# A change to a kernel

A Trainium2 kernel in raw Bass. Each change is traced through the code before it is run; then its result is given, and at the end why.

## The inputs

From the reference program:

~~~python
D_MODEL = 2048
BATCH = 1
SEQ = 512
DEPTH = 1
CHUNK = 64
D_MIX = D_MODEL
ATTN_WIDTH = D_MIX // 2
SSD_WIDTH = D_MIX - ATTN_WIDTH
ATTN_HEAD_DIM = 128
ATTN_Q_HEADS = ATTN_WIDTH // ATTN_HEAD_DIM
ATTN_KV_HEADS = 2
ROPE_THETA = 500000.0
ROPE_PARTIAL_DIV = 4
IDX_HEADS = 16
IDX_HEAD_DIM = 64
IDX_TOPK_MAX = 256
Q_BLOCK = 128
SSD_HEAD_DIM = 64
SSD_HEADS = SSD_WIDTH // SSD_HEAD_DIM
SSD_GROUPS = 4
SSD_HEADS_PER_GROUP = SSD_HEADS // SSD_GROUPS
SSD_STATE = 128
SSD_CONV = 4
SSD_CHUNK = CHUNK
SSD_XBC_WIDTH = SSD_WIDTH + 2 * SSD_GROUPS * SSD_STATE
DEEPNORM_ALPHA = (2.0 * DEPTH) ** 0.25
DEEPNORM_BETA = (8.0 * DEPTH) ** -0.25
LN_EPS = 1e-5
RMS_EPS = 1e-5
IN_WIDTHS = (
    ATTN_Q_HEADS * ATTN_HEAD_DIM,
    ATTN_KV_HEADS * ATTN_HEAD_DIM,
    ATTN_KV_HEADS * ATTN_HEAD_DIM,
    ATTN_WIDTH,
    IDX_HEADS * IDX_HEAD_DIM,
    IDX_HEAD_DIM,
    IDX_HEADS,
    SSD_WIDTH,
    SSD_XBC_WIDTH,
    SSD_HEADS,
)
IN_TOTAL = sum(IN_WIDTHS)
VALUE_COL = 2
def setup_inputs(seed=0):
    out = dict(first_inputs(seed))
    for name, value in second_inputs(seed + 1).items():
        if name != "x":
            out[name + "_2"] = value
    return out
def setup_inputs(seed=0):
    import zlib
    import numpy as np
    out = dict(_drawn_inputs(seed))
    spreads = {}
    factors = {'conv_b': 7.585,
     'ln_b': 3.834,
     'norm1_g_2': 5.291,
     'gm_norm_g_2': 8.0,
     'gm_bs_2': 4.269,
     'q_norm_g_2': 8.0,
     'k_norm_g_2': 8.0,
     'out_norm_g_2': 6.091,
     'norm2_g_2': 4.954,
     'b_group_2': 8.0,
     'b_route_2': 8.0}
    for name, (base, spread) in spreads.items():
        noise = np.random.default_rng([zlib.crc32(name.encode()), seed]).standard_normal(out[name].shape)
        drawn = base * np.exp(spread * noise) if base else spread * noise
        out[name] = __import__('jax').numpy.asarray(drawn.astype(out[name].dtype))
    for name, factor in factors.items():
        out[name] = (out[name] * factor).astype(out[name].dtype)
    return out
~~~

## The kernel

This version passes the check below. Parts that the changes do not touch are left out, as marked.

~~~python
import concourse.bass as bass
from concourse import mybir
from contextlib import ExitStack
import numpy as np
F32 = mybir.dt.float32
I32 = mybir.dt.int32
ALU = mybir.AluOpType
ACT = mybir.ActivationFunctionType
AX = mybir.AxisListType
P = 128
S = 512
D = 2048
TT = S // P
# ... lines 14 to 28 left out
def host_constants():
# ... lines 30 to 40 left out
    parts = {
# ... lines 42 to 46 left out
        "neg_ones": -np.ones((P, P)),
        "ones": np.ones((P, P)),
# ... lines 49 to 66 left out
CONST, COLS = host_constants()
# ... lines 68 to 82 left out
def program(nc, a, out):
    ctx = ExitStack()
    with ctx:
# ... lines 86 to 99 left out
        C = {k: cst[:, i:j] for k, (i, j) in COLS.items()}
        ident = C["ident"]
# ... lines 102 to 122 left out
        after = RA[:, 9216:9344]
# ... lines 124 to 145 left out
        T2 = RA[:, 4096:6144].rearrange("p (t e) -> p t e", t=TT)
        V2 = RA[:, 6144:8192].rearrange("p (t e) -> p t e", t=TT)
        SQ = RA[:, 8192:10240].rearrange("p (t e) -> p t e", t=TT)
# ... lines 149 to 206 left out
        nm = sb("nm", [P, 2, 4])
        sm = sb("sm", [P, 2, 4])
        rc = sb("rc", [P, 2, 4])
# ... lines 210 to 270 left out
        chunks += [("qi", w_in, C_QI + 512 * i, 512, 16, True) for i in range(2)]
        chunks += [("q", w_in, C_Q + 512 * i, 512, 16, True) for i in range(2)]
        chunks += [("kv", w_in, C_K, 512, 16, True)]
        chunks += [("za", w_in, C_ZA + 512 * i, 512, 16, False) for i in range(2)]
        chunks += [("out", w_out, 512 * i, 512, 16, True) for i in range(4)]
        chunks += [(k, w_in2, c, 512, 16, True) for k, c in (("q2", 1024), ("k2", 1536), ("v2", 2048), ("va", 512), ("ua", 0))]
        chunks += [("out2", w_out2, 512 * i, 512, 8, True) for i in range(4)]
        first = {}
        for n, ch in enumerate(chunks):
            first.setdefault(ch[0], n)
        loads, load_of = [], {}
        landed = [0, 0, 0, 0]
        for c, ch in enumerate(chunks):
            for q in range(ch[4] // 4):
                n = len(loads)
                landed[n % 4] += 32 if ch[0] == "small" else 16
                load_of[c, q] = (n % 4, landed[n % 4])
                loads.append((c, q))
        use, times = {}, [0] * 8
        def plan(key, b):
            use[key] = (b, times[b])
            times[b] += 1
        aux = [0]
        def plan_aux(key):
            plan(key, 4 + aux[0] % 4)
            aux[0] += 1
        def posts(c):
            kind = chunks[c][0]
            i = c - first[kind]
            if kind == "xbc":
                return [("T", c, j) for j in range(4)] if i < 3 else []
            if kind in ("q", "qi", "q2", "k2"):
                return [("T", c, j) for j in range(4)]
            return []
        MODSUM_AT = {(2, 10): 0, (5, 2): 1, (9, 4): 2, (13, 4): 3, (15, 4): 4}
        MODSUM = {18: 5}
# ... lines 307 to 313 stand in the diff
        FRONT_AT = {at_step(SSD_FIRST + 2 * i): i for i in range(16)}
        BACK_AT = {at_step(SSD_FIRST + 2 + 2 * i): i for i in range(16)}
        GATED_AT = (first["qi"] + 1, 1)
        STAGES = [list(range(0, 18)), list(range(18, 27))]
        IX_AT = first["q"]
# ... lines 319 to 324 stand in the diff
        HALVES = [(g, i, hh) for g in range(KVH) for i in range(TT) for hh in range(2)]
        LOGITS_AT, TURN_AT, PV_AT = {}, {}, {}
        t = 4
        for u, (g, i, hh) in enumerate(HALVES):
            LOGITS_AT[t] = u
            for f in range(i // 2 + 1):
                TURN_AT[t + 2 + f] = (u, f)
            PV_AT[t + 3 + i // 2] = u
# ... lines 333 to 339 stand in the diff
        LAST2 = first["out2"] + 3
        ATT_MODSTEPS = [1, 3, 5, 7, 9, 11, 13, 15, 21, 23, 25, 27, 29, 31]
        for kt in range(KD):
            plan_aux(("xT", kt))
        plan_aux("pack")
        def plan_inside(c):
            for kt in range(KD):
                if (c, kt) in MODSUM_AT:
# ... lines 348 to 353 stand in the diff
                    plan_aux(("IX", i, hd))
                if (c, kt) == KI_AT:
                    plan_aux(("T", first["small"], 0))
                if (c, kt) == CUM_AT:
                    plan_aux("cum")
                if (c, kt) in FRONT_AT:
                    i = FRONT_AT[c, kt]
                    plan(("G", i), 6 + i % 2)
                    plan(("AC", i), 4)
                if (c, kt) in BACK_AT:
                    i = BACK_AT[c, kt]
                    plan(("Y", i), 5)
                    if i < 12:
                        plan(("ST", i), 6 + i % 2)
                if (c, kt) == GATED_AT:
                    for ct in range(8):
                        plan_aux(("ZT", ct))
                if (c, kt) == KV_AT:
                    for j in range(KVH):
                        plan_aux(("T", first["kv"], j))
                t = KD * (c - SB_AT) + kt
                if t in SUMS_AT:
                    plan(("O", SUMS_AT[t]), 7)
                if t in SCORES_AT:
                    for j in range(3):
                        plan(("Z", SCORES_AT[t], j), 4 + j)
                if t in HEAD_AT:
                    plan(("yT", HEAD_AT[t]), 7)
                if t == SPATIAL_AT:
                    for tt in range(TT):
                        plan(("SPG", tt), 4 + tt)
                if (c, kt) == GATED2_AT:
                    for g in range(4):
                        plan(("yT", 4 + g), 4 + g)
                if (c, kt) == FOLD_AT:
                    plan("fold", 4)
                for k in TURN_ROWS_AT.get((c, kt), ()):
                    plan(("hR", k), 4 + k % 3)
                t = KD * (c - ZA_AT) + kt
                if t in PV_AT:
                    plan(("PV", PV_AT[t]), 7)
                if t in TURN_AT:
                    plan(("PT", *TURN_AT[t]), 6)
                if t in LOGITS_AT:
                    for r in range(2):
                        plan(("S", LOGITS_AT[t], r), 4 + r)
        for n, stage in enumerate(STAGES):
            for c in stage:
                for j in range(4):
                    plan(("P", c, j), j)
# ... lines 404 to 410 stand in the diff
                plan_aux(k)
            if n == 0:
                for tt in range(TT):
                    for q in range(4):
                        plan_aux(("hT", tt, q))
                plan_aux("wsT")
            if n == 1:
                plan("LT", 7)
                for tt in range(TT):
                    for q in range(2):
                        plan(("hS", tt, q), 4 + (2 * tt + q) % 3)
                for x in range(2):
                    plan(("LTT", x), 4 + x)
                plan("rank", 6)
                plan("slots", 4)
        bank_full = [sem(f"bank_full{i}") for i in range(8)]
        bank_free = [sem(f"bank_free{i}") for i in range(8)]
        def filled(eng, key):
            b, n = use[key]
            eng.wait_ge(bank_full[b], n + 1)
            return ps[b]
        def freed(key):
            b, n = use[key]
            return bank_free[b], n + 1
        small_landed = sem("small_landed")
        x_landed = sem("x_landed")
        slot_free = sem("slot_free")
        w_landed = [sem(f"w_landed{i}") for i in range(4)]
        mod_landed = [sem("mod_landed0"), sem("mod_landed1")]
        mod_used = sem("mod_used")
        mod_ready = sem("mod_ready")
        xT_dve, xT_act = sem("xT_dve"), sem("xT_act")
        SMALL = []
        N_SMALL = 23
        LAST_OUT, FIRST_IN = first["out"] + 3, first["q2"]
# ... lines 446 to 451 left out
        def _(sp):
# ... lines 453 to 487 left out
            for c, q in loads:
# ... lines 489 to 502 left out
                if (c, q) == (first["out2"] + 1, 1):
                    filled(sp, ("P", first["ua"], 3))
                    expert_piece(0)
                    expert_piece(1)
                if (c, q) == (first["out2"] + 2, 1):
# ... lines 508 to 623 left out
        def _(pe):
# ... lines 625 to 660 left out
            def logits(u):
                g, i, hh = HALVES[u]
                nk = (i + 1) * P
                if u == 0:
                    for j in range(KVH):
                        pe.wait_ge(*freed(("T", first["kv"], j)))
# ... lines 667 to 685 left out
            def scores(h):
                if h == 0:
                    for jj in range(4):
                        pe.wait_ge(*freed(("T", first["q2"], jj)))
                        pe.wait_ge(*freed(("T", first["k2"], jj)))
# ... lines 691 to 696 left out
            def log_a(h):
                pe.wait_ge(sem("fail_ready"), h + 1)
                for j in (0, 1, 3, 2):
                    bk = zbank(h, j)
                    n = S - P * j
                    for jj in range(j, 4):
                        nc.tensor.matmul(bk[:, (jj - j) * P:n], C["neg_from"] if jj == j else C["neg_ones"], tri(SPall, jj),
                                         start=False, stop=False, skip_group_check=True)
                    ins = nc.tensor.matmul(bk[:, 0:P], ident, C["not_before"], start=False, stop=True, skip_group_check=True)
                    ins.then_inc(sem("log_a_ready"), 1)
            def values(h):
                pe.wait_ge(sem("a_ready"), h + 1)
                bk = claim(("O", h))
                for i in range(TT):
                    for j in range(i + 1):
                        ins = nc.tensor.matmul(bk[:, i * P:(i + 1) * P], tri(ATall, j)[:, (i - j) * P:(i - j + 1) * P], V2[:, j, h * P:(h + 1) * P],
                                               start=j == 0, stop=j == i)
                full(ins, ("O", h))
            def spatial():
                pe.wait_ge(sem("va_ready"), 1)
                for tt in range(TT):
                    bk = claim(("SPG", tt))
                    for g in range(4):
                        ins = nc.tensor.matmul(bk[:, g * P:(g + 1) * P], WS[:, g, :], VA[:, tt, g * P:(g + 1) * P], start=True, stop=True)
                    full(ins, ("SPG", tt))
            def beside(c, kt):
                t = KD * (c - SB_AT) + kt
                if t in SUMS_AT:
                    values(SUMS_AT[t])
                if t in SCORES_AT:
                    scores(SCORES_AT[t])
                if t in LOGA_AT:
                    log_a(LOGA_AT[t])
                if t in HEAD_AT:
                    h = HEAD_AT[t]
                    pe.wait_ge(sem("head_ready"), h + 1)
                    transposes(("yT", h), [Y[:, tt, 512 + h * P:512 + (h + 1) * P] for tt in range(TT)])
                if t == SPATIAL_AT:
                    spatial()
                if (c, kt) == GATED2_AT:
                    pe.wait_ge(sem("spatial_ready"), 1)
                    for g in range(4):
                        transposes(("yT", 4 + g), [Y[:, tt, g * P:(g + 1) * P] for tt in range(TT)])
                if (c, kt) == FOLD_AT:
                    bk = claim("fold")
                    pe.wait_ge(sem("shift_folded"), 1)
                    full(nc.tensor.matmul(bk[:, 0:36], C["ones"], wsh, start=True, stop=True), "fold")
                for k in TURN_ROWS_AT.get((c, kt), ()):
                    pe.wait_ge(sem("part_ready"), 8)
                    transposes(("hR", k), [Hh[:, tt, 0, k, :] for tt in range(TT)])
                if (c, kt) in MODSUM_AT:
# ... lines 748 to 753 stand in the diff
                    pe.wait_ge(sem("ki_ready"), 1)
                    transposes(("T", first["small"], 0), [TK[:, tt, :] for tt in range(TT)])
                if (c, kt) == CUM_AT:
                    step_sums()
                if (c, kt) in FRONT_AT:
                    ssd_front(FRONT_AT[c, kt])
                if (c, kt) in BACK_AT:
                    ssd_back(BACK_AT[c, kt])
                if (c, kt) == GATED_AT:
                    for ct in range(8):
                        pe.wait_ge(sem("gated_ready"), 4)
                        transposes(("ZT", ct), [Z[:, tt, ct * P:(ct + 1) * P] for tt in range(TT)])
                if (c, kt) == KV_AT:
                    pe.wait_ge(sem("rope_ready"), first["kv"] - first["qi"] + 1)
                    for j in range(KVH):
                        transposes(("T", first["kv"], j), [T[:, tt, j * P:(j + 1) * P] for tt in range(TT)])
                t = KD * (c - ZA_AT) + kt
                if t in PV_AT:
                    values_of(PV_AT[t])
                if t in TURN_AT:
                    turn_probs(*TURN_AT[t])
                if t in LOGITS_AT:
                    logits(LOGITS_AT[t])
            def project(c):
                kind, w, col, width, kk, token_major = chunks[c]
                act = {"out": M, "out2": yT}.get(kind, X)
                banks = []
                for kt in range(kk):
                    ka = (kt + 8) % KD if kind == "out" else kt
                    if kind == "out" and kt == 8:
                        pe.wait_ge(sem("attended"), 8)
                    if c == first["out2"]:
                        pe.wait_ge(*freed(("yT", kt)))
                    s, count = load_of[c, kt // 4]
# ... lines 788 to 868 left out
            def mod_sum(v):
                bk = claim(("mod", v))
                pe.wait_ge(mod_ready, v + 1)
                for n in range(4):
                    rhs = macc_halves[:, :, 256 * n:256 * n + 256] if v in (3, 4) else macc[:, 512 * n:512 * n + 512]
                    ins = nc.tensor.matmul(bk[32 * n:32 * n + 32, :], C["ones"][:, 0:32], rhs, start=True, stop=True)
                full(ins, ("mod", v))
            def post(c):
                kind = chunks[c][0]
                i = c - first[kind]
                for key in posts(c):
                    j = key[2]
                    if kind == "xbc":
                        pe.wait_ge(sem("silu_done"), 4 * i + j + 1)
                        src = SL[:, j, :] if i < 2 else bfm[:, j, :]
                        transposes(key, [src[:, tt * P:(tt + 1) * P] for tt in range(TT)])
                    elif kind in ("q2", "k2"):
                        pe.wait_ge(sem("norm_ready"), 2 if kind == "k2" else 1)
                        transposes(key, [T2[:, tt, j * P:(j + 1) * P] for tt in range(TT)])
                    else:
                        pe.wait_ge(sem("rope_ready"), c - first["qi"] + 1)
                        transposes(key, [T[:, tt, j * P:(j + 1) * P] for tt in range(TT)])
            def index_scores(part):
                pe.wait_ge(sem("index_turned"), 1)
                for m in part:
                    hd, i = IX[m]
                    bk = claim(("IX", i, hd))
                    lo, nk = 64 * (hd % 2), (i + 1) * P
                    full(nc.tensor.matmul(bk[:, 0:nk], qiT[lo:lo + 64, hd // 2, i * P:nk], kiT[lo:lo + 64, 0:nk], start=True, stop=True),
                         ("IX", i, hd))
            def step_sums():
                bk = claim("cum")
                pe.wait_ge(sem("dtA_ready"), 1)
                flat = dtA[:, :, :].rearrange("p t h -> p (t h)")
                nc.tensor.matmul(bk[:, 0:64], C["upto"], flat, start=True, stop=True)
                full(nc.tensor.matmul(bk[:, 64:128], C["ones"], flat, start=True, stop=True), "cum")
            def stage(n):
                for c in STAGES[n]:
                    if c == LAST_OUT:
                        project_tiles(c, {2: (0,), 3: (1, 2)})
                    elif c == LAST2:
                        project_tiles(c, {})
                    elif c == FIRST_IN:
                        project_tiles(c, {0: (3,)})
                        pe.wait_ge(sem("late_landed"), 32)
                        transposes("wsT", [WS[:, g, :] for g in range(4)])
                    else:
                        project(c)
                    if c == 0:
                        pe.wait_ge(small_landed, 16 * N_SMALL)
# ... lines 919 to 925 stand in the diff
                transposes(("xT", kt), [Hx[:, tt, kt, :] for tt in range(TT)])
            pe.wait_ge(sem("ident_landed"), 16)
            pe.wait_ge(x_landed, 16 * TT)
            for kt in range(4):
                turn_x(kt)
            stage(0)
            stage(1)
            turn_rows(3)
            route_rows(2)
            route_rows(3)
            pe.wait_ge(sem("logits_act"), 1)
            pe.wait_ge(sem("logits_dve"), 1)
            for x in range(2):
                bk = claim(("LTT", x))
                rows = slice(64 * x, 64 * x + 36)
                for tt in range(TT):
                    ins = nc.tensor.transpose(bk[:, tt * 36:(tt + 1) * 36], LTs[rows, tt * P:(tt + 1) * P], ident[rows, rows])
                full(ins, ("LTT", x))
            bk = claim("rank")
            pe.wait_ge(sem("choice_ready"), 1)
            nc.tensor.matmul(bk[:, 0:P], C["before"], EM.rearrange("p t e -> p (t e)"), start=True, stop=False, skip_group_check=True)
            for s in range(TT):
                ins = nc.tensor.matmul(bk[:, (s + 1) * NE:P + NE].rearrange("p (t e) -> p t e", e=NE), C["ones"],
                                       EM[:, s, :].unsqueeze(1).to_broadcast([P, TT - s, NE]), start=False, stop=s == TT - 1, skip_group_check=True)
            full(ins, "rank")
            bk = claim("slots")
            pe.wait_ge(sem("onehots_ready"), 1)
            for m in range(8):
                ins = nc.tensor.matmul(bk[:, 0:NCOL], OS[:, m, :], BV[:, m, :], start=m == 0, stop=m == 7)
            full(ins, "slots")
            pe.wait_ge(sem("tables_ready"), 1)
            def turn(w, landed, taken):
                pe.wait_ge(sem(f"xg_landed{w}"), landed)
                if taken is not None:
                    pe.wait_ge(sem("t_taken"), taken)
# ... lines 961 to 1021 left out
        def _(act):
            st = Steps(act, sem("act_done"))
            def fn(dst, src, func, s=None, v=None, **kw):
                st.do(nc.scalar.activation(dst, src, func, **kw), s, v)
            for tt in range(TT):
                act.dma_start(H[:, tt, :], a["x"][0, tt * P:(tt + 1) * P, :]).then_inc(x_landed, 16)
            for kt in range(1, KD, 2):
                bk = filled(act, ("xT", kt))
                fn(X[:, kt, :], bk[:, :], ACT.Copy, *freed(("xT", kt)))
            act.wait_ge(small_landed, 16 * N_SMALL)
            fn(csil[:, :], ccol[:, :], ACT.Silu, sem("csil_ready"))
            def take_post(c):
                kind = chunks[c][0]
                i = c - first[kind]
                for key in posts(c):
                    j = key[2]
                    bk = filled(act, key)
                    if kind == "xbc":
                        src = bk[:, :].rearrange("p (t e) -> p t e", t=TT)
                        dst = xs[:, :, (4 * i + j) * P:(4 * i + j + 1) * P] if i < 2 else btm[:, :, j * P:(j + 1) * P]
                        fn(dst, src, ACT.Copy, *freed(key))
                    elif kind == "q":
                        fn(qT[:, 4 * i + j, :], bk[:, :], ACT.Copy, *freed(key))
                    elif kind == "qi":
                        fn(qiT[:, 4 * i + j, :], bk[:, :], ACT.Copy, *freed(key))
                    elif kind == "q2":
                        fn(qT2[:, j, :], bk[:, :], ACT.Copy, *freed(key), scale=pack[:, 102:103])
                    elif kind == "k2":
                        fn(kT2[:, j, :], bk[:, :], ACT.Copy, *freed(key), scale=pack[:, 97:98])
            def work(c):
                kind = chunks[c][0]
                i = c - first[kind]
                for j in range(4):
                    key = ("P", c, j)
                    if kind == "xbc":
                        if j == 0 and c > 0:
                            take_post(c - 1)
                        act.wait_ge(sem("conv_done"), 4 * i + j + 1)
                        dst = SL[:, j, :] if i < 2 else (bfm if i == 2 else cfm)[:, j, :]
                        fn(dst, CV[:, j % 2, :], ACT.Silu, sem("silu_done"))
                    elif kind == "z":
                        fn(Z[:, j, i * 512:(i + 1) * 512], filled(act, key)[:, :], ACT.Silu, *freed(key))
                    elif kind == "small":
                        fn(SM[:, j, :], filled(act, key)[:, 0:96], ACT.Copy, *freed(key))
                    elif kind in ("q", "kv", "qi"):
                        bk = filled(act, key)
                        if kind == "kv":
                            fn(V[:, j, :], bk[:, 256:512], ACT.Copy)
                        fn(T[:, j, :], bk[:, :], ACT.Copy, *freed(key))
                    elif kind == "za":
                        if i:
                            act.wait_ge(sem("attended"), j + 1)
                        fn(ZA[j], filled(act, key)[:, :], ACT.Silu, *freed(key))
# ... lines 1075 to 1083 stand in the diff
                                fn(XP[:, k, :], filled(act, ("hR", k))[:, :], ACT.Copy, *freed(("hR", k)))
                        square_part(i, j)
                    elif kind == "v2":
                        fn(V2[:, j, :], filled(act, key)[:, :], ACT.Copy, *freed(key))
                if kind in ("small", "q", "kv", "qi", "va", "q2", "k2", "ua"):
                    st.settle()
                    act.sem_inc(sem("copied"), 1)
                if kind in ("q2", "k2"):
                    act.wait_ge(sem("mean_ready"), ("q2", "k2").index(kind) + 1)
                    fn(rs[:, 0:16], rs[:, 0:16], ACT.Sqrt, sem("root_ready"))
            def square_part(i, j):
                act.wait_ge(sem("part_ready"), 4 * i + j + 1)
                fn(junk, H[:, j, i * 512:(i + 1) * 512], ACT.Square, accum_out=ss[:, 4 * j + i:4 * j + i + 1])
                st.settle()
                act.sem_inc(sem("part_squared"), 1)
            def take_rows(tt):
                key = ("hS", tt, 0)
                bk = filled(act, key)
                if tt >= 2:
                    act.wait_ge(sem("rows_routed"), tt - 1)
                fn(XS[tt % 2][:, 0:4, :], bk[:, :].rearrange("p (j t) -> p j t", j=4), ACT.Copy, *freed(key))
            def store_row(tt):
                act.dma_start(xn2_d[tt * P:(tt + 1) * P, :], XNs[tt]).then_inc(sem("xn_stored"), 16)
            def root_row(tt):
                act.wait_ge(sem("row_mean"), tt + 1)
                fn(rs[:, 16 + tt:17 + tt], rs[:, 16 + tt:17 + tt], ACT.Sqrt, sem("row_root"))
            def scale_row(tt):
                if tt == 2:
                    act.wait_ge(sem("first_routed"), 1)
                act.wait_ge(sem("row_root"), tt + 1)
                fn(XNs[tt], H[:, tt, :], ACT.Copy, scale=rs[:, 16 + tt:17 + tt])
                st.settle()
                store_row(tt)
            def last_rows():
                square_part(3, 0)
# ... lines 1119 to 1132 left out
                fn(LTs[0:36, :], filled(act, "LT")[0:36, :], ACT.Copy, sem("logits_act"))
                act.wait_ge(sem("row_scaled"), 1)
                store_row(3)
                for u in range(2):
                    fn(xg[u], C["ones"][:, 0:1].to_broadcast([P, 1024]), ACT.Copy, sem("xg_zero"), scale=0.0)
# ... lines 1138 to 1153 left out
            def steps_upto(i):
# ... lines 1155 to 1157 left out
                for r in range(SR):
                    h = 4 * g + r
                    fn(Mt[i % 3][:, r, :], C["upto"], ACT.Copy, scale=dtA[:, c, h:h + 1])
                st.settle()
                act.sem_inc(sem("steps_ready"), 1)
            def squares(i):
                c, g = divmod(i, SG)
                act.wait_ge(sem("gate_done"), c + 1)
                fn(sqj, Z[:, c, g * 256:(g + 1) * 256], ACT.Square, accum_out=ss[:, i:i + 1])
                st.settle()
                act.sem_inc(sem("ms_summed"), 1)
            def ssd_first():
                key = ("T", first["small"], 0)
                fn(kiT, filled(act, key)[:, :], ACT.Copy, *freed(key))
# ... lines 1172 to 1182 left out
            def take_gated():
                for ct in range(8):
                    fn(M[:, 8 + ct, :], filled(act, ("ZT", ct))[:, :], ACT.Copy, *freed(("ZT", ct)), scale=pack[:, 80 + ct:81 + ct])
            def take_keys():
                for j in range(KVH):
                    key = ("T", first["kv"], j)
                    fn(kT[:, j, :], filled(act, key)[:, :], ACT.Copy, *freed(key))
            def take_probs(u, f):
# ... lines 1191 to 1196 left out
                fn(PT[u % 2][:, 2 * f:2 * f + n, :], bk[:, 0:256 * n].rearrange("p (k n) -> p k n", k=n), ACT.Copy, *freed(key))
            def exps(u):
# ... lines 1199 to 1201 left out
                for r in range(2):
                    p = Pb[u % 2][:, r, 0:nk]
                    fn(p, p, ACT.Exp, bias=nm[:, u % 2, r:r + 1], accum_out=sm[:, u % 2, r:r + 1])
# ... lines 1205 to 1221 left out
                    fn(tri(ATall, j), src, ACT.Exp, *(freed(("Z", h, (0, 1, 2, 1)[j])) if j != 1 else (None, None)))
                act.wait_ge(*freed(("Z", h, 2)))
                act.sem_inc(sem("a_ready"), 1)
            def head_root(h):
                act.wait_ge(sem("head_mean"), h + 1)
                fn(rs[:, 16 + 4 * h:20 + 4 * h], rs[:, 16 + 4 * h:20 + 4 * h], ACT.Sqrt, sem("head_root"))
            def take_head(h):
                key = ("yT", h)
                ct = (h + 4) % 8
                fn(yT[:, h, :], filled(act, key)[:, :], ACT.Copy, *freed(key), scale=pack[:, 88 + ct:89 + ct])
            def va_root():
                act.wait_ge(sem("mean_ready"), 3)
                fn(rs[:, 0:16], rs[:, 0:16], ACT.Sqrt, sem("root_ready"))
            def store_gates():
                act.wait_ge(sem("mod_out"), 6)
                for n, v in enumerate((2, 5)):
                    act.dma_start(gates_d[n].rearrange("(p k) -> p k", k=KD), MV[:, v, :]).then_inc(sem("gate_stored"), 16)
            def gated2():
                act.wait_ge(sem("mean_ready"), 4)
                fn(rs[:, 0:16], rs[:, 0:16], ACT.Sqrt, sem("root_ready"))
                for g in range(4):
                    take_head(4 + g)
                for half in range(2):
                    act.dma_start(gate2[64 * half:64 * half + 64, :], gates_d[1, 1024 * half:1024 * half + 1024].partition_broadcast(64)).then_inc(sem("gate2_landed"), 16)
            def stage(n):
                for c in STAGES[n]:
                    if c == LAST2:
                        last_rows()
                        continue
                    if c == SB_AT:
                        store_gates()
                        soften(0)
                        weigh(0)
                        soften(1)
                        head_root(0)
# ... lines 1257 to 1264 stand in the diff
                        continue
                    if c == SB_AT + 1:
                        soften(3)
                        head_root(2)
                        take_head(2)
                        weigh(3)
                        act.wait_ge(sem("gate_stored"), 32)
                        act.dma_start(gate, bcast_row(gates_d[0])).then_inc(sem("gate_landed"), 16)
                        head_root(3)
                        take_head(3)
                        work(c)
                        gated2()
                        continue
                    if chunks[c][0] == "xbc":
                        for j in range(4):
                            key = ("P", c, j)
                            fn(RAW[:, j, :], filled(act, key)[:, :], ACT.Copy, *freed(key))
                    if c == Z_AT:
                        ssd_first()
                    for kt in range(KD):
                        if (c, kt) in FRONT_AT:
                            i = FRONT_AT[c, kt]
                            decays(i)
                            if i + 2 < 16:
                                steps_upto(i + 2)
                    if c == Z_AT + 2:
                        ssd_last()
                    if c == GATED_AT[0]:
                        take_gated()
                    for kt in range(KD):
                        t = KD * (c - ZA_AT) + kt
                        if (c, kt) == KV_AT:
                            take_keys()
                        if t in TURN_AT:
# ... lines 1299 to 1304 stand in the diff
                        index_relu(c)
                    if c > STAGES[n][0] and chunks[c][0] != "xbc":
                        take_post(c - 1)
                    if c == IX_AT:
                        st.settle()
                        act.sem_inc(sem("index_turned"), 1)
                        index_relu(c)
                    work(c)
                    if chunks[c][0] == "small":
                        act.wait_ge(sem("dt_in"), 1)
                        fn(dna[:, :, :], dna[:, :, :], ACT.Exp)
                        fn(ea[:, :], alog[:, :], ACT.Exp)
                        st.settle()
                        fn(dna[:, :, :], dna[:, :, :], ACT.Ln, sem("dt_log"), bias=1.0)
                take_post(STAGES[n][-1])
            stage(0)
            act.wait_ge(sem("attended"), 8)
            act.dma_start(lng, bcast_row(a["ln_g"][0])).then_inc(sem("ln_landed"), 16)
            act.dma_start(lnb, bcast_row(a["ln_b"][0])).then_inc(sem("ln_landed"), 16)
            def standard_row(tt):
                act.wait_ge(sem("var_ready"), tt + 1)
                fn(rs[:, tt:tt + 1], rs[:, tt:tt + 1], ACT.Sqrt, sem("var_root"))
                act.wait_ge(sem("shift_ready"), tt + 1)
                fn(H[:, tt, :], H[:, tt, :], ACT.Identity, sem("standard_row"), scale=rs[:, tt:tt + 1], bias=mv[:, tt, 0:1])
            def square_row(tt):
                if tt == 3:
                    for q in range(4):
                        filled(act, ("hT", 0, q))
                act.wait_ge(sem("h_rows"), tt + 1)
                fn(XR[tt], H[:, tt, :], ACT.Square, sem("squares_done"), accum_out=ss[:, tt:tt + 1])
            def normal_row(tt):
                act.wait_ge(sem("msq_ready"), tt + 1)
                fn(ss[:, 8 + tt:9 + tt], rs[:, 4 + tt:5 + tt], ACT.Sqrt)
                st.settle()
                fn(XR[tt], H[:, tt, :], ACT.Copy, sem("xn_tile"), scale=ss[:, 8 + tt:9 + tt])
# ... lines 1340 to 1358 left out
            stage(1)
# ... lines 1360 to 1363 left out
            def copy_gu(u):
                nc.scalar.activation(GUs[u], ps[2][:, 0:256], ACT.Copy).then_inc(sem("gu_copied"), 1)
            def silu_gate(u):
                nc.scalar.activation(SGt[u], ps[3][:, 0:256].rearrange("p (m x s) -> p m x s", m=2, x=2)[:, :, 0, :], ACT.Silu).then_inc(sem("silu_gate"), 1)
# ... lines 1368 to 1391 left out
        def _(dve):
# ... lines 1393 to 1422 left out
            def mod_take(vec):
                key = ("mod", vec)
                bk = filled(dve, key)
                if vec in (3, 4):
                    shape = "p (h b j) -> p h b j"
                    own = per(C["own32"].unsqueeze(1).to_broadcast([P, 2, 32]), [P, 2, 32, 8])
# ... lines 1429 to 1432 left out
                else:
                    modm = macc[:, 0:S].rearrange("p (b k) -> p b k", k=KD)
                    tt_(modm, bk[:, :].rearrange("p (b k) -> p b k", k=KD), per(C["own32"], [P, 32, KD]), ALU.mult, *freed(key))
# ... lines 1436 to 1442 left out
            def time_steps():
                ts(after, C["upto"], -1.0, 1.0, ALU.mult, ALU.add)
# ... lines 1445 to 1471 left out
            def choose():
                ts(BIAS[0], C["late_chunk"], NEG, None, ALU.mult)
# ... lines 1474 to 1478 left out
                for i in range(1, TT):
                    diag = BIAS[i][:, i * P:(i + 1) * P]
                    step(i, v.scalar_tensor_tensor(out=diag, in0=C["late_chunk"], scalar=OUT_OF_REACH, in1=diag, op0=ALU.mult, op1=ALU.add))
# ... lines 1482 to 1516 left out
            def out_last(c):
# ... lines 1518 to 1540 left out
                tt_(WS[:, :, :], bk[:, :].rearrange("p (g t) -> p g t", g=4), C["upto"].unsqueeze(1).to_broadcast([P, 4, P]), ALU.mult, *freed("wsT"))
# ... lines 1542 to 1549 left out
            def rotate(view, cos, sin, heads, half):
                for tt in range(TT):
# ... lines 1552 to 1555 left out
                    co = C[cos][:, tt * 2 * half:(tt + 1) * 2 * half].unsqueeze(1).to_broadcast([P, heads, 2 * half])
                    si = C[sin][:, tt * 2 * half:(tt + 1) * 2 * half].unsqueeze(1).to_broadcast([P, heads, 2 * half])
# ... lines 1558 to 1567 left out
            def work(c):
                kind = chunks[c][0]
                i = c - first[kind]
# ... lines 1571 to 1593 left out
                elif kind in ("q", "kv", "qi"):
                    dve.wait_ge(sem("copied"), c - first["qi"] + 2)
# ... lines 1596 to 1611 left out
                elif kind in ("q2", "k2"):
                    n = ("q2", "k2").index(kind)
                    dve.wait_ge(sem("copied"), 7 + n)
                    sq = SQ[:, :, :].rearrange("p t (h d) -> p (t h) d", d=P)
# ... lines 1616 to 1619 left out
                    x = T2[:, :, :].rearrange("p t (h d) -> p (t h) d", d=P)
# ... lines 1621 to 1631 left out
            def add_part(c, tt):
                key = ("P", c, tt)
                cols = slice((c - first["out2"]) * 512, (c - first["out2"] + 1) * 512)
# ... lines 1635 to 1676 left out
            def middle(i):
                dve.wait_ge(sem("diff_exp"), i + 1)
                bk = filled(dve, ("G", i))
                tt_(Gm, bk[:, 0:P], C["upto"], ALU.mult, *freed(("G", i)))
# ... lines 1681 to 1721 left out
            def logits(u):
# ... lines 1723 to 1733 left out
                ts(nm[:, u % 2, 0:2], mx[:, u % 2, 0:2], -1.0, None, ALU.mult, s=sem("max_ready"))
            def normalise(u):
                nk = (HALVES[u][1] + 1) * P
                dve.wait_ge(sem("exp_done"), u + 1)
                st.do(v.reciprocal(rc[:, u % 2, 0:2], sm[:, u % 2, 0:2]))
                st.settle()
                p = Pb[u % 2][:, :, 0:nk]
                tt_(p, p, per(rc[:, u % 2, 0:2], [P, 2, nk]), ALU.mult, sem("probs_ready"))
# ... lines 1742 to 1752 left out
            def attend(t):
                if t in LOGITS_AT:
                    logits(LOGITS_AT[t])
                if t - 1 in LOGITS_AT:
                    normalise(LOGITS_AT[t - 1])
# ... lines 1758 to 1776 left out
            def softplus(h):
# ... lines 1778 to 1780 left out
                for j in range(4):
                    part = tri(SPall, j)[:, 0:P]
                    tt_(part, part, C["before"], ALU.mult)
# ... lines 1784 to 1800 left out
            def va_mean():
                dve.wait_ge(sem("copied"), 9)
                tt_(SQ, VA, VA, ALU.mult)
                st.settle()
                st.do(v.tensor_reduce(ss[:, 0:16], SQ[:, :, :].rearrange("p t (h d) -> p (t h) d", d=P), AX.X, ALU.add))
# ... lines 1806 to 1813 left out
            def gate_spatial():
# ... lines 1815 to 1825 left out
                tt_(SQ, ya, ya, ALU.mult)
                st.settle()
                st.do(v.tensor_reduce(ss[:, 0:16], SQ[:, :, :].rearrange("p t (h d) -> p (t h) d", d=P), AX.X, ALU.add))
# ... lines 1829 to 1836 left out
            def stage(n):
                for c in STAGES[n]:
# ... lines 1839 to 1885 left out
                    if c == IX_AT:
# ... lines 1887 to 1891 left out
                    else:
                        work(c)
                    if chunks[c][0] == "small":
                        time_steps()
                    if c == IX_AT:
                        choose()
            stage(0)
            stage(1)
# ... lines 1900 to 1914 left out
            def first_of(onehot, scratch_max, width):
                rank = C["rank4" if width == 4 else "rank8"].unsqueeze(1).to_broadcast([P, TT, width])
# ... lines 1917 to 1950 left out
            tt_(prod, E12, C["block_no"][:, 0:NE].unsqueeze(1).unsqueeze(1).to_broadcast([P, 2, TT, NE]), ALU.mult)
# ... lines 1952 to 1957 left out
            tt_(cnt, per(bk[:, P:P + NE], [P, NE, 7]), C["thresholds"][:, 1:8].unsqueeze(1).to_broadcast([P, NE, 7]), ALU.is_gt, *freed("rank"))
# ... lines 1959 to 1963 left out
            tt_(passed, per(rank_[:, :], [P, 8, 7]), C["thresholds"][:, 1:8].unsqueeze(1).to_broadcast([P, 8, 7]), ALU.is_ge)
            st.do(v.tensor_tensor_scan(bend[:, :], C["ones"][:, 0:NE], nbk[:, :], 0.0, ALU.mult, ALU.add))
# ... lines 1966 to 1970 left out
            stt(nbk[:, :], nbk[:, :], NE - 1.0, C["block_no"][:, 0:NE], ALU.add, ALU.subtract)
            st.settle()
            tt_(OS.rearrange("p m (h s) -> p m h s", h=2), slot[:, :].unsqueeze(2).unsqueeze(2).to_broadcast([P, 8, 2, BLK]),
                C["block_no"].unsqueeze(1).unsqueeze(1).to_broadcast([P, 8, 2, BLK]), ALU.is_equal)
# ... lines 1975 to 1984 left out
            tt_(BV, per(blk[:, :], [P, 8, NCOL]), C["block_no"][:, 0:NCOL].unsqueeze(1).to_broadcast([P, 8, NCOL]), ALU.is_equal)
            st.settle()
            tt_(BV, BV, per(C["pick_no"], [P, 8, NCOL]), ALU.mult, sem("onehots_ready"))
            bk = filled(dve, "slots")
            ts(fsc, bk[:, 0:NCOL], 0.0, C["nowhere"], ALU.is_equal, ALU.mult)
# ... lines 1990 to 1993 left out
            stt(gi[:, :], fsc, C["half_off"], fgo, ALU.add, ALU.add)
            ts(si[:, :], fsc, C["half_off"], None, ALU.add)
            st.settle()
            dve.sem_inc(sem("tables_ready"), 1)
            tt_(over_of, bend[0:1, :].unsqueeze(1).to_broadcast([1, NOVER, NE]), per(C["block_no"][0:1, 0:NOVER], [1, NOVER, NE]), ALU.is_le)
# ... lines 1999 to 2085 left out
~~~

## The check

Each version is built for the chip and then run in the instruction-level simulator with its race detector on. The run must end, and the outputs must be finite and agree with the reference within bounds. A version can fail by a data race, a semaphore race, a deadlock, NaN or inf, wrong values, a read of memory that it has not written, or a refusal by the build. The simulator fills memory that was never written with NaN and refuses most reads of bytes that still belong to an earlier tile.

## Change 1, to the kernel above

~~~diff
--- before.py
+++ after.py
@@ -307,7 +307,7 @@
         MODSTEPS = {0: 8, 1: 8, 2: 8, 3: 8, 8: 8, 11: 8, 14: 10, 15: 8, 16: 8}
         SSD_MODSTEPS = 8
         Z_AT = first["z"]
-        SSD_FIRST = 7
+        SSD_FIRST = 8
         def at_step(t):
             return Z_AT + t // KD, t % KD
         KI_AT, CUM_AT = at_step(4), at_step(5)
@@ -319,6 +319,7 @@
         IX = [(hd + u, i) for hd in range(0, IH, 2) for i in range(1, TT) for u in range(2)]
         TURN_QI_AT = (IX_AT, 4)
         INDEX_AT = {(IX_AT + (6 + n) // KD, (6 + n) % KD): range(4 * n, 4 * n + 4) for n in range(len(IX) // 4)}
+        POST_AT = {(c + 1, 12): c for c in (first["qi"], first["q"], first["q"] + 1, first["q2"], first["k2"])}
         ZA_AT = first["za"]
         def att_step(t):
             return ZA_AT + t // KD, t % KD
@@ -333,7 +334,7 @@
             t += 1 + i // 2
         KV_AT = att_step(3)
         SB_AT = first["va"]
-        SCORES_AT, LOGA_AT, SUMS_AT, HEAD_AT, SPATIAL_AT = {1: 0, 7: 1, 13: 2, 19: 3}, {5: 0, 11: 1, 17: 2, 24: 3}, {7: 0, 13: 1, 19: 2, 26: 3}, {11: 0, 17: 1, 23: 2, 30: 3}, 31
+        SCORES_AT, LOGA_AT, SUMS_AT, HEAD_AT, SPATIAL_AT = {1: 0, 7: 1, 13: 2, 19: 3}, {5: 0, 11: 1, 17: 2, 24: 3}, {7: 0, 13: 1, 19: 2, 26: 3}, {11: 0, 18: 1, 23: 2, 30: 3}, 31
         GATED2_AT = (first["out2"], 3)
         FOLD_AT = (first["out2"] + 1, 6)
         TURN_ROWS_AT = {(first["out2"] + 2, 2 + n): (2 * n, 2 * n + 1) for n in range(4)}
@@ -348,6 +349,9 @@
                     plan_aux(("mod", MODSUM_AT[c, kt]))
                 if (c, kt) == TURN_QI_AT:
                     for k in posts(IX_AT - 1):
+                        plan_aux(k)
+                if (c, kt) in POST_AT:
+                    for k in posts(POST_AT[c, kt]):
                         plan_aux(k)
                 for m in INDEX_AT.get((c, kt), ()):
                     hd, i = IX[m]
@@ -404,7 +408,7 @@
                 plan_inside(c)
                 if c in MODSUM:
                     plan_aux(("mod", MODSUM[c]))
-                if c > stage[0] and c != IX_AT:
+                if c > stage[0] and c != IX_AT and c - 1 not in POST_AT.values():
                     for k in posts(c - 1):
                         plan_aux(k)
             for k in posts(stage[-1]):
@@ -748,6 +752,8 @@
                     mod_sum(MODSUM_AT[c, kt])
                 if (c, kt) == TURN_QI_AT:
                     post(IX_AT - 1)
+                if (c, kt) in POST_AT:
+                    post(POST_AT[c, kt])
                 if (c, kt) in INDEX_AT:
                     index_scores(INDEX_AT[c, kt])
                 if (c, kt) == KI_AT:
@@ -919,7 +925,7 @@
                         transposes("pack", [packrow[0:102, :]])
                     if c in MODSUM:
                         mod_sum(MODSUM[c])
-                    if c > STAGES[n][0] and c != IX_AT:
+                    if c > STAGES[n][0] and c != IX_AT and c - 1 not in POST_AT.values():
                         post(c - 1)
                 post(STAGES[n][-1])
             def turn_x(kt):
@@ -1075,9 +1081,11 @@
                     elif kind in ("va", "ua"):
                         fn((VA if kind == "va" else UA)[:, j, :], filled(act, key)[:, :], ACT.Gelu, *freed(key))
                     elif kind in ("q2", "k2"):
-                        bk = filled(act, key)
-                        fn(T2[:, j, :], bk[:, :], ACT.Copy)
-                        fn(SQ[:, j, :], bk[:, :], ACT.Square, *freed(key))
+                        fn(T2[:, j, :], filled(act, key)[:, :], ACT.Copy, *freed(key))
+                        if j == 3:
+                            for tt in range(TT):
+                                act.wait_ge(*freed(("P", c, tt)))
+                                fn(SQ[:, tt, :], T2[:, tt, :], ACT.Square)
                     elif kind == "out2":
                         if i == 2 and j == 0:
                             for k in range(1, 8, 2):
@@ -1257,8 +1265,8 @@
                         weigh(1)
                         take_head(0)
                         soften(2)
+                        work(c)
                         head_root(1)
-                        work(c)
                         weigh(2)
                         take_head(1)
                         va_root()
@@ -1299,6 +1307,8 @@
                             take_probs(*TURN_AT[t])
                         if t in LOGITS_AT:
                             exps(LOGITS_AT[t])
+                            if LOGITS_AT[t] == 7:
+                                fn(nm[:, 0, 2:3], rc[:, 0, 2:3], ACT.Silu)
                             if LOGITS_AT[t] == 15:
                                 load_rows()
                     if c == IX_AT + 1:
~~~

### Trace

1. The hunks in order.
 - `SSD_FIRST` goes 7 to 8: moves `FRONT_AT`/`BACK_AT`, banks 4 to 7.
 - `POST_AT` is new: five turns go to `(c + 1, 12)`.
 - `HEAD_AT` key 17 becomes 18: `("yT", 1)`, bank 7.
 - Planning: `POST_AT` keys use `plan_aux` inside the chunk, and the end-of-chunk plan is suppressed.
 - TensorE: `post(POST_AT[c, kt])` in `beside`, with the matching suppression in `stage`.
 - ScalarE, q2/k2: `SQ` is now squared from `T2` in SBUF after all four copies.
 - ScalarE, `SB_AT`: `work(c)` moves before `head_root(1)`.
 - ScalarE, after `exps(7)`: `fn(nm[:, 0, 2:3], rc[:, 0, 2:3], ACT.Silu)`.

2. Chunk numbers. `D_MODEL` 2048 and the 18-chunk stage 0 fit xbc 0-3, small 4, z 5-6, qi 7-8, q 9-10, kv 11, za 12-13, out 14-17. Stage 1 is q2 18, k2 19, v2 20, va 21, ua 22, out2 23-26. The definitions of the first few chunks are not printed, but `MODSUM = {18: 5}` and the stage lists agree with this.

3. SSD shift. Fronts were at t = 7, 9, ..., 37; now 8, 10, ..., 38. The first trip is (5,8), a middle one (i=4) is t=16, that is (6,0), and the last is (7,6). Backs are at t = 10, 12, ..., 40, so the last is (7,8), ahead of `GATED_AT` (8,1). Does any pair change order? Front i and back i-1 still share a step, and both plan and `beside` take the front first. `KI_AT` (5,4) and `CUM_AT` (5,5) still come before. ScalarE walks the same dictionary, so `decays(4)` to `decays(11)` now fall in chunk 6. `G4` is issued at (6,0), which does not need `work(6)`; it needs the P banks of chunk 5 released, and `work(5)` has run by then. The VectorE side (lines 1839 to 1885) is not printed. The printed lines show no cycle here.

4. `POST_AT` trips. The values are 7, 9, 10, 18, 19, at steps (8,12), (10,12), (11,12), (19,12), (20,12). Chunk 8 stays at `TURN_QI_AT` (9,4). Is any post doubled or lost? For c=8, c-1=7 is in the values and is suppressed in both loops; for c=9, `c != IX_AT` suppresses. Each is issued once. Bank order: the plan goes MODSUM, TURN_QI, POST, INDEX, and `beside` has the same order. INDEX ends at (10,1), before (10,12). At (8,12) the eight `ZT` uses of (8,1) come earlier in both. Claims and plans therefore agree.

5. Can the earlier post hang? `post(7)` waits `rope_ready` 1. That needs VectorE to rotate T after `copied` 2, which ScalarE gives in `work(7)` from banks filled at the end of chunk 7. TensorE at (8,12) is already past that. For 18, `norm_ready` 1 needs `copied` 7: small, qi twice, q twice and kv make 6, and q2 makes 7. The root follows in `work(18)`. `mod_sum(5)` after chunk 18 also precedes (19,12). No wait depends on later TensorE work.

6. Can T or T2 be overwritten while still being turned? ScalarE calls `take_post(c - 1)` before `work(c)`, and that waits `filled` for each transpose, so the reads of T precede the next copies. `scores(0)` at (21,1) waits `freed` for all q2/k2 turns, which now come no later than (20,12). Safe.

7. `SQ` from `T2`. For each j, `fn(T2[:, j, :], ..., *freed(key))` increments `bank_free[j]` on completion. Then `act.wait_ge(*freed(("P", c, tt)))` waits n+1 for each tt before the Square reads `T2[:, tt, :]`. The Trainium skill says that a semaphore is what makes a same-engine read-after-write safe, and here one exists. The next increment of that bank comes only from the next chunk's copy on the same queue, so no other increment can meet the wait. `settle` precedes `copied`, so VectorE sees the full SQ and does not rewrite T2 early. Earlier readers of SQ ended before `norm_ready`, which `take_post(18)` covers. Both operands are legal in SBUF.

8. Head turn 1 at t=18. Bank 7 order: `O1` at 13, `yT1` at 18, `O2` at 19, the same in plan and issue. `log_a(2)` at 17 already preceded the head within that step. No change in bank order.

9. `work(21)` before `head_root(1)`. `work` needs P banks filled at t=15. Up to there TensorE needs scores 0 to 2, log_a 0 and 1, values 0 and 1, and head 0. Their ScalarE sources `soften(0)`, `soften(1)`, `weigh(0)`, `weigh(1)` and `head_root(0)` all lie before `work(c)`, as does `take_head(0)`. Head 1 is needed only at t=18, after `head_root(1)` can run. `log_a(2)` at 17 has `soften(2)` behind it; VectorE may stall on root 1 meanwhile, but ScalarE reaches it after `work`. No cycle is visible.

10. The Silu. `nm`, `sm`, `rc` are `[P, 2, 4]`. After `exps(7)` it reads `rc[:, 0, 2:3]`. Who writes column 2? The printed writer is `v.reciprocal(rc[:, u % 2, 0:2], ...)`, columns 0 and 1 only, for u=0, for u=7 and for u=15 alike. The other use is `per(rc[:, u % 2, 0:2], ...)`, a read. No memset or copy into `rc` column 2 is printed, and `sb("rc", ...)` fills nothing in the lines shown. The destination `nm[:, 0, 2:3]` is not read by any printed line (`bias=nm[:, u % 2, r:r + 1]`, r = 0, 1), so the result is discarded; it evidently serves to bring Silu's table set in early. That leaves outputs intact, but the instruction still reads four bytes in each of 128 partitions that hold the NaN fill.

11. Does the Silu also race? VectorE's concurrent reciprocal writes columns 0:2 and its `nm` write is columns 0:2, so the bytes are disjoint. It has no race, only the unwritten source.

12. Weighing. The schedule moves close on matching plan and issue order and on the waits traced. The one fault found is `rc[:, 0, 2:3]`, read on every schedule at the exps of half 7 and never written by a printed line. The check names reading unwritten memory as a failure. The remaining doubts are an unseen initialisation of `rc` and whether a discarded result escapes notice. The forecast is a read of never-written memory, met in the attention part of stage 0.

Verdict before the run: it reads memory that it has not written, or goes out of bounds (chance of passing: 21 in 100).

### Result

The version read memory that it had not written, or went out of bounds.

~~~text
RuntimeError: Attempt to read data for sbuf tensor rc (id: 34) accessed memory that's uninitialized
~~~

## Trying a fix

Step 10 found it: the message's tensor `rc` (id 34) is the source `rc[:, 0, 2:3]` of the new Silu. The repair must supply a finite, landed column; `C["upto"]` is one ScalarE already reads in `steps_upto`, whereas `rc` columns 0 and 1 belong to VectorE.

~~~diff
--- before.py
+++ after.py
@@ -1309,5 +1309,5 @@
                             exps(LOGITS_AT[t])
                             if LOGITS_AT[t] == 7:
-                                fn(nm[:, 0, 2:3], rc[:, 0, 2:3], ACT.Silu)
+                                fn(nm[:, 0, 2:3], C["upto"][:, 0:1], ACT.Silu)
                             if LOGITS_AT[t] == 15:
                                 load_rows()
~~~

The Silu keeps its place and its discarded destination, and now reads a constant that ScalarE already used during the state-space steps, so the source is written and no concurrent writer of it is printed. No semaphore count or space total changes. The remaining risk is a second fault hidden behind the early stop, in the later turns, the q2/k2 squares or the moved `work(c)`; the traced orders of these show none, so a pass is likely. Chance of passing: 82 in 100.

The patched version passed the check.

The run confirms that the refused read was the fault and that no other fault shows with the change's other hunks in place; none of those was tested alone, and the patched version was not run on a chip. The patch cures the fault: the operand now has contents. It adds no wait and gives up no part of the change. Filling column 2 of `rc` beforehand would also serve, at the price of one more instruction.

## Why change 1 failed

The deciding rule, that memory never written may as a rule not be read, comes from the check's text; it holds for an operand whose result is thrown away too. Before the change no printed line read past column 1 of `rc`, so its unfilled columns did no harm.

The likely aim of the added Silu, inferred rather than stated, is to bring the Silu table in early: the Trainium skill's ScalarE page says a switch to another set costs about 2.66 µs.

On a chip the read would return stale bytes, and the result goes to a column that no printed line uses, so likely only the checker objects (not run).

The trace in hindsight. Step 10 decided it by setting the column read against the columns written. The result settles the doubts in step 12: no left-out line had initialised `rc` column 2 by then, and a discarded result does not hide the read. Step 3 rested on the left-out VectorE stage loop, and step 9 on left-out `soften` and `weigh` bodies. The patched version keeps every moved schedule entry and passed, so those closures hold in the simulator. The trace named no second fault, and none showed.

To carry over. When a change adds an instruction whose result is discarded, check its source as strictly as any other operand: compare the exact columns it reads with the columns that some earlier instruction writes.
